# A change to a kernel

A Trainium2 kernel in raw Bass. Each change is traced through the code before it is run; then its result is given, and at the end why.

## The inputs

From the reference program:

~~~python
D_MODEL = 1024
BATCH = 1
SEQ = 1024
DEPTH = 1
GRID_W = 64
CTX_LEN = 256
N_HEADS = 8
N_KV_HEADS = 2
HEAD_DIM = 64
GROUP = N_HEADS // N_KV_HEADS
ATTN_W = N_HEADS * HEAD_DIM
KV_W = N_KV_HEADS * HEAD_DIM
WINDOW = 128
BLOCK = 128
HYENA_W = D_MODEL // 2
HYENA_ORDER = 2
FILTER_BANDS = 16
FILTER_EMB = 1 + 2 * FILTER_BANDS
FILTER_HIDDEN = 64
DECAY_TARGET = 1e-2
FAST_DECAY_PCT = 0.3
SLOW_DECAY_PCT = 1.5
ROPE_BASE = 10000.0
AXIS_ROT = HEAD_DIM // 2
N_EXPERTS = 16
EC_CAPACITY = 2
D_FF = 2048
N_BRANCHES = 2
EPS = 1e-6
NEG = -1e30
OFF_Q = 3 * HYENA_W
OFF_K = OFF_Q + ATTN_W
OFF_V = OFF_K + KV_W
OFF_G = OFF_V + KV_W
IN_W = OFF_G + N_BRANCHES * D_MODEL
kernel_name = 'hybrid_hyena_swa_ec_dit_layer'
~~~

The reference program's inputs, by name, type and shape:

~~~text
x: float32 [1, 1024, 1024]
c: float32 [1, 1024]
ctx: float32 [1, 256, 1024]
c_ctx: float32 [1024]
ada_w: float32 [1, 1024, 6144]
ada_b: float32 [1, 6144]
norm1: float32 [1, 1024]
norm2: float32 [1, 1024]
w_in: float32 [1, 1024, 4352]
conv_w: float32 [1, 3, 1536]
conv_b: float32 [1, 1536]
filt_w1: float32 [1, 33, 64]
filt_b1: float32 [1, 64]
filt_w2: float32 [1, 64, 64]
filt_b2: float32 [1, 64]
filt_w3: float32 [1, 64, 64]
filt_b3: float32 [1, 64]
filt_freq: float32 [1, 64]
filt_out: float32 [1, 64, 2048]
hyena_bias: float32 [1, 2, 512]
q_norm: float32 [1, 64]
k_norm: float32 [1, 64]
attn_sink: float32 [1, 8]
w_branch_a: float32 [1, 512, 1024]
w_branch_b: float32 [1, 512, 1024]
w_out: float32 [1, 1024, 1024]
router: float32 [1, 1024, 16]
w_gate: float32 [1, 16, 1024, 2048]
w_up: float32 [1, 16, 1024, 2048]
w_down: float32 [1, 16, 2048, 1024]
~~~

## The kernel

This version passes the check below. Parts that the changes do not touch are left out, as marked.

~~~python
from contextlib import ExitStack
import numpy as np
import concourse.bass as bass
from concourse import mybir
P = 128
D = 1024
L = 1024
LC = 256
KD = D // P
NT = L // P
NTC = LC // P
NTA = NT + NTC
# ... lines 13 to 19 left out
NH = 8
NKV = 2
HD = 64
OFF_Q = 3 * HY
OFF_G = OFF_Q + NH * HD + 2 * NKV * HD
# ... lines 25 to 40 left out
NG = NH + NKV
GRP = NH // NKV
# ... lines 43 to 73 left out
def shape_constants():
# ... lines 75 to 92 left out
    sel = np.zeros((NH, GRP, P), f)
# ... lines 94 to 99 left out
    for j in range(GRP):
        for kv in range(NKV):
            sel[NKV * j + kv, j, HD * kv:HD * kv + HD] = 1.0
    return {
        "sel": sel.reshape(NH, -1),
# ... lines 105 to 112 left out
def build(nc, A, out):
    root = ExitStack()
    with root:
        taken = []
        def sem(name):
            taken.append(nc.alloc_semaphore(name=name))
            return taken[-1]
# ... lines 120 to 123 left out
        def scope(stack):
            def sb(name, shape, dt=F32):
                return stack.enter_context(nc.sbuf_tensor(name, shape, dt))
            def ps(name, shape, dt=F32):
                return stack.enter_context(nc.psum_tensor(name, shape, dt))
            return sb, ps
        g = {"nc": nc, "sem": sem, "scope": scope, "A": A, "out": out}
        sb, _ = scope(root)
        g["z_dram"] = nc.dram_tensor("z_dram", [OFF_Q, L], F32).ap()
        g["gate_dram"] = nc.dram_tensor("gate_dram", [2 * D, L], F32).ap()
        g["yb_dram"] = nc.dram_tensor("yb_dram", [NH * HD, L], F32).ap()
        g["mb_dram"] = nc.dram_tensor("mb_dram", [D, L // 2], F32).ap()
        g["xn2_dram"] = nc.dram_tensor("xn2_dram", [L, D], F32).ap()
        g["ident"] = sb("ident", [P, P])
# ... lines 138 to 144 left out
        right, filters = ExitStack(), ExitStack()
        g["hid"] = right.enter_context(nc.sbuf_tensor("hid", [H2, L // 2], F32, side="right"))
        with ExitStack() as s12:
            sb12, _ = scope(s12)
            g["qkv"] = sb12("qkv", [P, NTA, QKV])
            g["sil"] = sb12("sil", [P, 2, KD])
            with ExitStack() as s:
                sbh, _ = scope(s)
                with ExitStack() as below:
                    g["ada"] = scope(below)[0]("ada", [P, 2 * D // 512, KD, 512])
                with ExitStack() as below:
                    g["h_parts"] = scope(below)[0]("h_parts", [P, 2, KD, LA])
                g["h_hi"] = sbh("h_hi", [P, KD, LA], F32R)
                g["h_lo"] = sbh("h_lo", [P, KD, LA], F32R)
                g["masks"] = [sbh(n, [P, P], BF16) for n in ("negI", "m_prev", "m_next")]
                g["nsink"], g["sinks"] = sbh("nsink", [P, NKV, GRP]), sbh("sinks", [P, GRP, NKV])
                with ExitStack() as below:
                    g["k_context"] = scope(below)[0]("k_context", [P, 2, NKV, LC], F32R)
                g["ub"] = sbh("ub", [P, L + 16])
                with ExitStack() as below:
                    g["q_first"] = scope(below)[0]("q_first", [P, NKV, GRP, P], F32R)
                with ExitStack() as below:
                    sbw, _ = scope(below)
                    g["hf"] = sbw("hf", [P, 3, 512])
                    g["rows1"], g["rows2"] = sbw("rows1", [80, P]), sbw("rows2", [56, P])
                with ExitStack() as below:
                    sbw, _ = scope(below)
# ... lines 172 to 177 stand in the diff
                give_back()
                right.enter_context(nc.sbuf_tensor("dft_pad", [P, 8], F32, side="right"))
                with ExitStack() as below:
                    g["tf_lo"] = below.enter_context(nc.sbuf_tensor("dft_lo", [P, TABLES, FC, LQ], F32R, side="right"))
                with ExitStack() as below:
                    g["ti"] = below.enter_context(nc.sbuf_tensor("idft_in", [P, 8, FC, LQ], F32, side="right"))
                g["tf"] = right.enter_context(nc.sbuf_tensor("dft_in", [P, TABLES, FC, LQ], F32, side="right"))
                with ExitStack() as below:
                    g["pm_hi_last"] = below.enter_context(nc.sbuf_tensor("pm_hi_last", [P, NT, 2, HC], F32R, side="right"))
                g["decay"] = filters.enter_context(nc.sbuf_tensor("decay_in", [P, NT, HY], F32, side="right"))
                g["fpm"] = filters.enter_context(nc.sbuf_tensor("fpm", [H2, ORD, 2, HY], F32, side="right"))
                g["y_out"] = filters.enter_context(nc.sbuf_tensor("y_out", [P, 2, 512], F32, side="right"))
                g["y_stored"] = [nc.alloc_semaphore(name=f"y_stored{i}") for i in range(2)]
                zeroth = attention(g)
        with ExitStack() as s:
            sby, _ = scope(s)
            with ExitStack() as below:
                sbw, _ = scope(below)
                g["wo_hi"], g["wo_lo"] = (sbw(n, [P, KD, D], F32R) for n in ("wo_hi", "wo_lo"))
            with ExitStack() as below:
                sbw, _ = scope(below)
                g["ya_r"], g["yb_r"], g["wa_lo"], g["wb_lo"] = (sbw(n, [P, NCH, D], F32R)
                                                                for n in ("ya_parts", "yb_parts", "w_a_lo", "w_b_lo"))
            with ExitStack() as below:
                sbw, _ = scope(below)
                sbw("pm_first_pad", [P, 96])
                g["pm_first"] = sbw("pm_first", [P, NT, 2, HC])
            with ExitStack() as below:
                sbw, _ = scope(below)
                sbw("pm_first_lo_pad", [P, 96])
                g["pm_first_lo"] = sbw("pm_first_lo", [P, NT, 2, HC], F32R)
            g["ya"] = sby("ya", [P, NCH, L])
            with ExitStack() as below:
                sbw, _ = scope(below)
                g["yb"], g["wa"], g["wb"] = (sbw(n, [P, NCH, D]) for n in ("yb_in", "w_a", "w_b"))
            first, then = hyena(g, right, filters)
            with ExitStack() as below:
# ... lines 215 to 217 left out
            with ExitStack() as below:
# ... lines 219 to 221 left out
            with ExitStack() as below:
# ... lines 223 to 225 left out
            g["ring"] = root.enter_context(nc.sbuf_tensor("ring", [P, RAW, 2048], F32, side="right"))
# ... lines 227 to 229 left out
        with ExitStack() as s:
            sbe, _ = scope(s)
# ... lines 232 to 234 left out
            with nc.Block() as block:
                @block.sync
                def _(sp):
# ... lines 238 to 247 left out
                def _(pe):
# ... lines 249 to 258 left out
                def _(act):
# ... lines 260 to 269 left out
                def _(pool):
# ... lines 271 to 275 left out
                def _(dve):
# ... lines 277 to 289 left out
def front(g):
    nc, sem, A = g["nc"], g["sem"], g["A"]
    ident, ones, cols1, cols2, mod = g["ident"], g["ones"], g["cols1"], g["cols2"], g["mod"]
# ... lines 293 to 303 left out
    for i, (u, _, _) in enumerate(groups):
# ... lines 305 to 311 left out
    with ExitStack() as s:
        sb, ps = g["scope"](s)
# ... lines 314 to 322 left out
        with ExitStack() as below:
            sbb, _ = g["scope"](below)
# ... lines 325 to 376 left out
        small_in, sq_ready, ssq_ready = sem("small_in"), sem("sq_ready"), sem("ssq_ready")
# ... lines 378 to 406 left out
        with nc.Block() as block:
            @block.sync
            def _(sp):
# ... lines 410 to 442 left out
                for u in range(UNITS):
                    if u == 2:
                        for t, n in ((cos, "rope_cos"), (sin, "rope_sin")):
                            sp.dma_start(t[:], A[n].rearrange("(t p) d -> p t d", p=P)).then_inc(small_in, 16)
# ... lines 447 to 454 left out
                    if u == 0:
                        for i in range(NG):
                            w_ = A["q_norm"] if i < NH else A["k_norm"]
                            sp.dma_start(wrow[:, i, :], w_[0, :].partition_broadcast(P)).then_inc(small_in, 16)
# ... lines 459 to 466 left out
            def _(pool):
                pool.memset(ident[:], 0.0).then_inc(consts, 1)
                pool.memset(ones[:], 1.0).then_inc(consts, 1)
                pool.wait_ge(consts, 2)
                pool.affine_select(out=ident[:], in_=ident[:], compare_op=ALU.not_equal, fill=1.0, base=0,
# ... lines 472 to 496 left out
            def _(act):
# ... lines 498 to 504 left out
                def high_part(u):
                    act.wait_ge(w_in[u % 2], 16 * (u // 2 + 1))
                    if u == 0:
                        for q in range(KD // 2):
                            k = slice(2 * q, 2 * q + 2)
                            act.activation(w_hi[0][:, k], w[:, 0, k], ACT.Copy).then_inc(w_hi_first, 1)
# ... lines 511 to 513 left out
                    act.activation(w_hi[u % 2][:], w[:, u % 2], ACT.Copy).then_inc(w_hi_ready, 1)
                def evacuate(i):
# ... lines 516 to 518 left out
                    if u < QKV_UNITS:
                        act.activation(qkv[:, c, UW * u:UW * u + UW], src[:, 0:UW], ACT.Copy).then_inc(evacuated, 1)
                    elif u < QKV_UNITS + HY_UNITS:
# ... lines 522 to 524 left out
                        act.activation(ub[:, 1 + 512 * h:513 + 512 * h], src, ACT.Copy).then_inc(evacuated, 1)
# ... lines 526 to 538 left out
                def turned_high(job):
                    act.wait_ge(turned, job + 1)
                    if job == FIRST_Q:
                        act.wait_ge(qn_ready, NTA)
                        for kv in range(NKV):
                            rows = head_rows(kv)
                            ins = act.activation(g["q_first"][rows, kv].rearrange("p j t -> p (j t)"), p_rows[rows, :],
                                                 ACT.Copy)
# ... lines 547 to 550 left out
                    for kv in range(NKV):
                        rows = head_rows(kv)
                        for dst, columns in key_parts(job, h_hi, rows, kv):
                            ins = act.activation(dst, bank_parts(rows)[:, columns], ACT.Copy)
                    ins.then_inc(part_hi, 1)
                    act.wait_ge(part_hi, job + 1)
                    for kv in range(NKV):
                        pairs = zip(key_parts(job, h_hi, head_rows(1 - kv), kv), key_parts(job, h_hi, head_rows(kv), kv))
                        for (dst, _), (src, _) in pairs:
                            ins = act.activation(dst, src.bitcast(F32), ACT.Copy)
# ... lines 561 to 582 left out
                for i, (h, k) in enumerate(GROUPS):
# ... lines 584 to 594 left out
                    act.activation(h_hi[:, k, a:a + n], hf[:, i % 3, :n], ACT.Copy).then_inc(hi_ready, 1)
# ... lines 596 to 627 left out
            def _(dve):
# ... lines 629 to 634 left out
                def weights_low(u):
                    dve.wait_ge(w_hi_ready, u)
                    dve.tensor_tensor(w_lo[u % 2][:], w[:, u % 2], w_hi[u % 2][:].bitcast(F32), ALU.subtract)\
# ... lines 638 to 679 left out
                def first_low(q):
                    dve.wait_ge(w_hi_first, q + 1)
                    k = slice(2 * q, 2 * q + 2)
                    dve.tensor_tensor(w_lo[0][:, k], w[:, 0, k], w_hi[0][:, k].bitcast(F32), ALU.subtract)\
# ... lines 684 to 703 left out
                def low_part(i):
# ... lines 705 to 707 left out
                    dve.tensor_tensor(h_lo[:, k, a:a + n], hf[:, i % 3, :n], h_hi[:, k, a:a + n].bitcast(F32),
                                      ALU.subtract).then_inc(lo_ready, 1)
# ... lines 710 to 741 left out
                def head_squares(i):
                    a = 0 if i < NT else NH
# ... lines 744 to 752 left out
                def norm_heads(p):
# ... lines 754 to 759 left out
                    if i < NT:
                        def pairs(t, spec):
                            return t[:, 0:NH].rearrange(spec, s=NKV, g=GRP)
                        dve.tensor_tensor(pairs(xn, "p (g s) d -> p s g d"), pairs(x, "p (s g) d -> p s g d"),
                                          pairs(r_, "p (s g) d -> p s g d"), ALU.mult)
                    dve.tensor_tensor(xn[:, NH:], x[:, NH:], r_[:, NH:], ALU.mult).then_inc(rope_step, 1)
                    rope_steps += 1
                    dve.wait_ge(rope_step, rope_steps)
                    if i >= NT:
                        dve.tensor_tensor(x[:, NH:], xn[:, NH:], wrow[:, NH:], ALU.mult).then_inc(qn_ready, 1)
# ... lines 770 to 781 left out
                    dve.tensor_tensor(x[:, :, 0:HD:2], rope[0], rope[1], ALU.subtract)
                    dve.tensor_tensor(x[:, :, 1:HD:2], rope[2], rope[3], ALU.add).then_inc(qn_ready, 1)
                def gate_rows():
# ... lines 785 to 793 left out
                    for q in range(4):
# ... lines 795 to 797 left out
                        dve.tensor_tensor(diag[:, q % 2], ident[:].unsqueeze(1).broadcast_to([P, 4, P]),
# ... lines 799 to 803 left out
                def turned_low(job):
                    dve.wait_ge(part_hi, job + 1)
                    for kv in range(NKV):
                        rows = head_rows(kv)
                        if job == FIRST_Q:
                            ins = dve.tensor_tensor(g["q_first"][head_rows(1 - kv), kv].rearrange("p j t -> p (j t)"),
                                                    p_rows[rows, :],
                                                    g["q_first"][rows, kv].rearrange("p j t -> p (j t)").bitcast(F32),
                                                    ALU.subtract)
                            continue
                        for (dst, columns), (high, _) in zip(key_parts(job, h_lo, rows, kv), key_parts(job, h_hi, rows, kv)):
                            ins = dve.tensor_tensor(dst, p_rows[rows, :].rearrange("p (c t) -> p c t", t=P)[:, columns],
                                                    high.bitcast(F32), ALU.subtract)
                    ins.then_inc(part_lo, 1)
                def zero_beside():
                    dve.wait_ge(group_done, first[QKV_UNITS])
                    dve.wait_ge(z_ready, NZ)
                    for kv in range(NKV):
# ... lines 822 to 834 left out
                for u in range(UNITS):
# ... lines 836 to 851 left out
                    if u == QKV_UNITS:
                        dve.wait_ge(small_in, 16 * (NG + 2))
# ... lines 854 to 885 left out
            def _(pe):
# ... lines 887 to 892 left out
                def turn_early(job):
# ... lines 894 to 898 left out
                    if job == FIRST_Q:
                        for j in range(GRP):
                            mm = pe.transpose(p_rows[:, P * j:P * j + P], qkv[:, 0, P * j:P * j + P], ident[:])
                    else:
                        for n, t in enumerate(KEY_TILES[job]):
                            mm = pe.transpose(p_rows[:, P * n:P * n + P], qkv[:, t, HD * NH:HD * NG], ident[:])
# ... lines 905 to 948 left out
                def turn_rows():
                    pe.wait_ge(rows_in, 48)
                    pe.wait_ge(rows2_in, 48)
                    pe.transpose(p_rows[:, 0:64], rows1[0:64], ident[0:64, 0:64])
                    pe.transpose(p_rows[:, 80:136], rows2[:], ident[0:56, 0:56]).then_inc(rows_t, 1)
                def fill(bank, count):
                    for _ in range(count):
                        pe.matmul(p_sec[:, bank, 0:P], ident[:], ident[:], start=True, stop=True)
                def turn_section(s_):
                    pe.wait_ge(section_copied, s_ + 1)
                    for c in range(4 * s_, 4 * s_ + 4):
                        mm = pe.transpose(p_mod[:, 2 * c:2 * c + 2], mod_rows[:, s_, P * (c % 4):P * (c % 4) + P],
                                          ident[0:2, 0:2])
# ... lines 962 to 965 left out
                pe.transpose(p_rows[:, 64:80], rows1[64:80], ident[64:80, 64:80]).then_inc(c_turned, 1)
# ... lines 967 to 986 left out
                def turn_tokens(i):
# ... lines 988 to 992 left out
                    for n, t in enumerate(tiles):
                        mm = pe.transpose(p_x[:, i % 3, P * n:P * n + P], x[:, t, P * k:P * k + P], ident[:])
# ... lines 995 to 1010 left out
                        turn_tokens(i)
                    project(n)
                for i in range(EARLY + 3, len(groups)):
                    project(i)
                    if i == EARLY + 4:
                        pe.wait_ge(sin_ready, 2)
                        pe.matmul(p_f[:], w3, hid[:], start=True, stop=True).then_inc(fz_ready, 1)
def inverse_root(dve, act_root, step, at, v, root, r, tmp, roots=1):
    dve.wait_ge(act_root, roots)
    dve.reciprocal(r, root).then_inc(step, 1)
    dve.wait_ge(step, at + 1)
    dve.tensor_tensor(tmp, r, r, ALU.mult).then_inc(step, 1)
    dve.wait_ge(step, at + 2)
    dve.tensor_tensor(tmp, tmp, v, ALU.mult).then_inc(step, 1)
    dve.wait_ge(step, at + 3)
    dve.tensor_scalar(tmp, tmp, -0.5, 1.5, ALU.mult, ALU.add).then_inc(step, 1)
    dve.wait_ge(step, at + 4)
    dve.tensor_tensor(r, r, tmp, ALU.mult).then_inc(step, 1)
    dve.wait_ge(step, at + 5)
def attention(g):
    nc, sem, A = g["nc"], g["sem"], g["A"]
    ident, qkv = g["ident"], g["qkv"]
    U = NT * NH
    SC = HD ** -0.5
    with ExitStack() as s:
# ... lines 1036 to 1047 stand in the diff
        o_raw = sb("o_raw", [P, 512])
        yb = g["y_out"]
        with ExitStack() as below:
            tf_hi = g["tf_hi"] = g["scope"](below)[0]("dft_hi", [P, TABLES, FC, LQ], F32R)
        fout, fpm = sb("fout", [H2, ORD, 2, HY]), g["fpm"]
# ... lines 1053 to 1059 stand in the diff
        s_done, max_ready, shift_ready, exp_ready = sem("s_done"), sem("max_ready"), sem("shift_ready"), sem("exp_ready")
        w_turned, c_turned, w_copied, c_copied = sem("w_turned"), sem("c_turned"), sem("w_copied"), sem("c_copied")
        pv_done, o_copied, yb_ready = sem("pv_done"), sem("o_copied"), sem("yb_ready")
        es0_ready, es_ready, r_step = sem("es0_ready"), sem("es_ready"), sem("r_step")
        r_turned, r_copied, r_spread = sem("r_turned"), sem("r_copied"), sem("r_spread")
        y_stored = g["y_stored"]
        def blocks(n):
            return list(range(max(0, n - 1), min(NT - 1, n + 1) + 1))
        def first_column(n):
            return 512 - P * len(blocks(n))
        def rows(kv):
            return slice(HD * kv, HD * kv + HD)
        def keys(table, kv, n):
            b = blocks(n)
            return table[:, b[0]:b[-1] + 1, L + P * kv:L + P * kv + P]
        def context(side, kv):
            return g["k_context"][:, side, kv, :]
        def values_bank(n):
            return p_w if n == NT - 1 else p_o
        def store(sp, n):
            sp.wait_ge(yb_ready, n + 1)
            for kv in range(NKV):
                dst = g["yb_dram"][HD * GRP * kv:HD * GRP * (kv + 1), P * n:P * n + P]
                sp.dma_start(dst.rearrange("(j d) t -> d j t", d=HD),
# ... lines 1084 to 1090 stand in the diff
                sp.dma_start(fout[FH * h:FH * h + FH].rearrange("h a b c -> h (a b c)"), A["filt_out"][0])\
                  .then_inc(fout_in, 16)
            sp.dma_start(g["decay"][:].rearrange("p t n -> p (t n)"), A["decay"]).then_inc(early_in, 16)
            sp.dma_start(g["tf"][:].rearrange("p m c n -> p (m c n)"), A["dft"]).then_inc(early_in, 16)
            for n in range(NT - 2):
                store(sp, n)
            sp.wait_ge(early_in, 32)
        def attention_sync_last(sp):
            for n in range(NT - 2, NT):
                store(sp, n)
        def attention_gpsimd(pool):
            pool.wait_ge(fout_in, 32)
            for z, op in ((0, ALU.add), (1, ALU.subtract)):
                pool.tensor_tensor(fpm[:, :, z, :], fout[:, :, 0, :], fout[:, :, 1, :], op).then_inc(fpm_ready, 1)
            pool.wait_ge(fpm_ready, 2)
        def output_copy(act, n):
            act.wait_ge(pv_done, n + 1)
            if n:
                act.wait_ge(yb_ready, n)
            act.activation(o_raw[:], values_bank(n)[:], ACT.Copy).then_inc(o_copied, 1)
        def attention_scalar(act):
            def q_high(n, bank):
                act.wait_ge(qk_turned, n)
                if n >= 4:
                    act.wait_ge(s_done, NH * (n - 2))
                for kv in range(NKV):
                    ins = act.activation(qS[n][rows(kv), kv].rearrange("p j t -> p (j t)"), bank[rows(kv), :],
                                         ACT.Copy)
                ins.then_inc(qk_hi, 1)
            def context_copy(u):
                n, h = divmod(u, NH)
                j, kv = divmod(h, NKV)
                act.wait_ge(c_turned, u + 1)
                if n >= 2 and h == 0:
                    act.wait_ge(pv_done, n - 1)
                act.activation(pT[n % 2][kv][:, 3:5, j, :], p_c[:, 0:LC].rearrange("p (c t) -> p c t", t=P), ACT.Copy)\
                   .then_inc(c_copied, 1)
            def sink_term(n):
                act.wait_ge(es0_ready, n + 1)
                act.activation(es[:, n % 2], es0[:, n % 2], ACT.Exp).then_inc(es_ready, 1)
            def high_table(m):
                if m == 0:
                    act.wait_ge(early_in, 32)
                    act.wait_ge(fpm_ready, 2)
                act.activation(tf_hi[:, m], tf[:, m], ACT.Copy).then_inc(table_high, 1)
# ... lines 1136 to 1141 stand in the diff
                    act.wait_ge(c_turned, u - 2)
                act.activation(probs[:, u % 3, 0:768 - a], p_s[:, u % 2, a:768], ACT.Exp, bias=nm[:, u:u + 1],
                               scale=SC, accum_out=rs[:, u:u + 1]).then_inc(exp_ready, 1)
                if u:
                    context_copy(u - 1)
                if h == 2 and n + 1 < NT:
                    q_high(n + 1, p_q)
                if h == 7:
                    sink_term(n)
                if h == 0 and n >= 2:
                    output_copy(act, n - 2)
                if 2 <= n < 2 + TABLES // 2 and h in (4, 5):
                    high_table(2 * (n - 2) + h - 4)
            context_copy(U - 1)
        def denominators(dve, n):
            dve.wait_ge(es_ready, n + 1)
            dve.wait_ge(exp_ready, NH * (n + 1))
# ... lines 1159 to 1171 stand in the diff
            if n >= 2:
                dve.wait_ge(y_stored[n % 2], 32 * (n // 2))
            dve.tensor_tensor(yb[:, n % 2], o_raw[:], p_o[:], ALU.mult).then_inc(yb_ready, 1)
        def attention_vector(dve):
            def q_low(n, bank):
                dve.wait_ge(qk_hi, n)
                for kv in range(NKV):
                    ins = dve.tensor_tensor(qS[n][rows(1 - kv), kv].rearrange("p j t -> p (j t)"), bank[rows(kv), :],
                                            qS[n][rows(kv), kv].rearrange("p j t -> p (j t)").bitcast(F32),
                                            ALU.subtract)
                ins.then_inc(qk_lo, 1)
            def shift(u):
                n, h = divmod(u, NH)
                j, kv = divmod(h, NKV)
                dve.wait_ge(s_done, u + 1)
                dve.reduce_max(mx[:, u:u + 1], p_s[:, u % 2, first_column(n):768], AX).then_inc(max_ready, 1)
                dve.wait_ge(max_ready, u + 1)
                dve.tensor_scalar(nm[:, u:u + 1], mx[:, u:u + 1], -SC, sinks[:, j, kv:kv + 1], ALU.mult, ALU.min)\
                   .then_inc(shift_ready, 1)
            def window_copy(u):
                n, h = divmod(u, NH)
                j, kv = divmod(h, NKV)
                c = len(blocks(n))
                dve.wait_ge(w_turned, u + 1)
                if n >= 2 and h == 0:
# ... lines 1197 to 1199 left out
            def sink_difference(n):
                if n >= 2:
                    dve.wait_ge(es_ready, n - 1)
                dve.wait_ge(shift_ready, NH * (n + 1))
                dve.tensor_tensor(es0[:, n % 2], nm[:, NH * n:NH * n + NH], sinks[:].rearrange("p j k -> p (j k)"),
                                  ALU.subtract).then_inc(es0_ready, 1)
            def low_table(m):
                dve.wait_ge(table_high, m + 1)
                dve.tensor_tensor(tf_lo[:, m], tf[:, m], tf_hi[:, m].bitcast(F32), ALU.subtract).then_inc(table_low, 1)
            shift(0)
            shift(1)
            for u in range(U):
                n, h = divmod(u, NH)
# ... lines 1213 to 1215 left out
                if h == 2 and n + 1 < NT:
                    q_low(n + 1, p_q)
                if h == 6:
                    sink_difference(n)
                if n >= 2 and h == 0:
                    divide(dve, n - 2)
                if n and h == 1:
                    denominators(dve, n - 1)
                if n and h == 5:
                    turned_copy(dve, n - 1)
                if 3 <= n < 3 + TABLES // 2 and h in (3, 4):
                    low_table(2 * (n - 3) + h - 3)
            dve.wait_ge(table_low, TABLES)
        def values(pe, n, part):
            b = blocks(n)
            tiles = [(i, t) for i, t in enumerate(b)] + [(3, NT), (4, NT + 1)]
            if part >= len(tiles):
                return
            if part == 0:
                pe.wait_ge(w_copied, NH * (n + 1))
                pe.wait_ge(c_copied, NH * (n + 1))
                if 0 < n < NT - 1:
                    pe.wait_ge(yb_ready, n)
            i, t = tiles[part]
            for kv in range(NKV):
                v = HD * (NG + kv)
                mm = pe.matmul(values_bank(n)[HD * kv:HD * kv + HD, :], qkv[:, t, v:v + HD],
                               pT[n % 2][kv][:, i].rearrange("p j t -> p (j t)"),
                               start=part == 0, stop=part == len(tiles) - 1)
# ... lines 1245 to 1260 stand in the diff
                for j in range(GRP):
                    mm = pe.transpose(bank[:, P * j:P * j + P], qkv[:, n, P * j:P * j + P], ident[:])
                mm.then_inc(qk_turned, 1)
            def fill(count):
                for _ in range(count):
                    pe.matmul(p_c[:], ident[:], qkv[:, 0, 0:512], start=True, stop=True)
            def scores(u):
                n, h = divmod(u, NH)
                j, kv = divmod(h, NKV)
                b, a, out = blocks(n), first_column(n), p_s[:, u % 2]
                both = qS[n][:, kv, j, :]
                near = out[:, a:512].rearrange("p (c t) -> p c t", t=P)
                if h == 0 and n:
                    pe.wait_ge(qk_lo, n)
                if u >= 2:
                    pe.wait_ge(exp_ready, u - 1)
                pe.matmul(near, both, keys(h_hi, kv, n), start=True, stop=False)
                pe.matmul(near, both, keys(h_lo, kv, n), start=False, stop=False)
                pe.matmul(out[:, 512:768], both, context(0, kv), start=True, stop=False)
                pe.matmul(out[:, 512:768], both, context(1, kv), start=False, stop=True)
                if b[0] < n:
                    mm = pe.matmul(out[:, a:a + P], negI[:], m_prev[:], start=False, stop=b[-1] == n)
                if b[-1] > n:
                    mm = pe.matmul(out[:, 512 - P:512], negI[:], m_next[:], start=False, stop=True)
                mm.then_inc(s_done, 1)
            def turn_probs(u):
                c = len(blocks(u // NH))
                pe.wait_ge(exp_ready, u + 1)
                if u:
                    pe.wait_ge(w_copied, u)
                for i in range(c):
                    mm = pe.transpose(p_w[:, P * i:P * i + P], probs[:, u % 3, P * i:P * i + P], ident[:])
                mm.then_inc(w_turned, 1)
                if u:
                    pe.wait_ge(c_copied, u)
                for i in range(NTC):
                    at = P * (c + i)
                    mm = pe.transpose(p_c[:, P * i:P * i + P], probs[:, u % 3, at:at + P], ident[:])
                mm.then_inc(c_turned, 1)
# ... lines 1300 to 1306 stand in the diff
                    scores(u + 2)
                turn_probs(u)
                if n >= 2 and h == 0:
                    spread(pe, n - 2)
                if h == 1 and n + 1 < NT:
                    if n:
                        pe.wait_ge(qk_lo, n)
                    if n >= 2:
                        pe.wait_ge(r_copied, n - 1)
                    turn_q(n + 1, p_q)
                if n and h == 5:
                    turn_r(pe, n - 1)
                if n and h >= 2:
                    values(pe, n - 1, h - 2)
        g["attention_tail"] = values, turn_r, spread, output_copy, denominators, turned_copy, divide
        g["attention_sems"] = s_done, exp_ready, c_copied, r_copied, o_copied, yb_ready, table_low, fpm_ready
    return ((attention_sync, attention_sync_last), attention_tensor, attention_scalar, attention_gpsimd,
            attention_vector)
def hyena(g, right, filters):
    with right, ExitStack() as outer:
        sbo, _ = g["scope"](outer)
        sbo("kspec_pad", [P, 96])
        with ExitStack() as below:
            sbb, _ = g["scope"](below)
            sbb("kspec_first", [P, FC, 2, 4, HC])
            g["pm_hi"] = sbb("pm_hi", [P, 2 * ORD - 1, NT, 2, HC], F32R)
        KS = sbo("kspec", [P, 2 * ORD, FC, 2, 4, HC])
        with ExitStack() as below:
            g["tf_again"] = g["scope"](below)[0]("dft_again", [P, 8, FC, LQ])
# ... lines 1336 to 1341 left out
        mm = pe.matmul(out, table[:, h, P * c:P * c + P], x[:, h], start=first and h == 0, stop=last and h == FC - 1)
# ... lines 1343 to 1346 left out
        mm = three(pe, out, hi[:, h, at], lo[:, h, at], x_hi[:, h], x_lo[:, h], first and h == 0, last and h == FC - 1)
    return mm
def spectra(g, KS):
    nc, sem, A = g["nc"], g["sem"], g["A"]
# ... lines 1351 to 1353 left out
    with ExitStack() as s:
        sb, ps = g["scope"](s)
        with ExitStack() as below:
            pm_lo = g["scope"](below)[0]("pm_lo", [P, 2, NT, 2, HC], F32R)
# ... lines 1358 to 1370 left out
        s_done, exp_ready, c_copied, r_copied, o_copied, yb_ready, table_low, fpm_ready = g["attention_sems"]
        U = NT * NH
# ... lines 1373 to 1406 left out
        def spectra_tensor(pe):
# ... lines 1408 to 1450 left out
            for part in range(2):
                values(pe, NT - 1, part)
            turn_r(pe, NT - 1)
            spread(pe, NT - 2)
            for part in range(2, 5):
                values(pe, NT - 1, part)
# ... lines 1457 to 1460 left out
            pe.wait_ge(r_copied, NT)
# ... lines 1462 to 1477 left out
        def spectra_scalar(act):
            def high_part(i, n):
                q = Q[n]
                act.wait_ge(pm_whole, 4 * i + n + 1)
                act.activation(high_at(i)[:, FC * q:FC * q + FC], pm_at(i)[:, FC * q:FC * q + FC], ACT.Copy)\
                   .then_inc(pm_high, 1)
            def even_copy(i, c):
# ... lines 1485 to 1488 left out
                act.activation(cp[:, k % 2].rearrange("p z n -> p (z n)"), pj[:, pair[j], 0], ACT.Copy).then_inc(cp_ready, 1)
# ... lines 1490 to 1506 left out
        def spectra_vector(dve):
# ... lines 1508 to 1528 left out
            def low_part(i, n):
                tiles = slice(FC * Q[n], FC * Q[n] + FC)
                dve.wait_ge(pm_high, 4 * i + n + 1)
                dve.tensor_tensor(pm_lo_at(i)[:, tiles], pm_at(i)[:, tiles], high_at(i)[:, tiles].bitcast(F32),
                                  ALU.subtract).then_inc(pm_ready, 1)
# ... lines 1534 to 1539 left out
            def even(i, c):
# ... lines 1541 to 1546 left out
                dve.tensor_tensor(half[:, k % 2, 1], cp[:, k % 2], other, ALU.subtract).then_inc(freed, 1)
            def both(i, c):
# ... lines 1549 to 1555 left out
                dve.tensor_tensor(k4[:, 1], half[:, k % 2], odd, ALU.subtract).then_inc(freed, 1)
# ... lines 1557 to 1591 left out
def convolve(g, KS):
    nc, sem, A = g["nc"], g["sem"], g["A"]
    ident, ya, tf, ti = g["ident"], g["ya"], g["tf_again"], g["ti"]
    SETS = 2 * ORD
    N = SETS * FC
    with ExitStack() as s:
        sb, ps = g["scope"](s)
# ... lines 1599 to 1674 left out
        def convolve_tensor(pe):
            def turn(i):
                if i >= 2:
                    pe.wait_ge(gated, 2 * (i - 1))
                for par in range(2):
                    for q2 in range(2):
# ... lines 1681 to 1683 left out
                        for h in range(FC):
                            for j in range(2):
                                at = 4 * P * h + 2 * q2 + par
                                to = HC * h + P * j
                                mm = pe.transpose(pj[:, n % 2, to:to + P],
                                                  ya[:, 2 * (i % 2) + j, at:at + 4 * P - 3:4], ident[:])
# ... lines 1690 to 1746 left out
        def branch_copy(act, j):
# ... lines 1748 to 1750 left out
            act.activation(staged[:], p_b[:, j % 2], ACT.Copy).then_inc(branch_read, 1)
            act.wait_ge(branch_read, j + 1)
            act.dma_start(g["mb_dram"][P * j:P * j + P, :], staged[:]).then_inc(branch_stored, 16)
        def convolve_scalar(act):
            def turned(i):
                for par in range(2):
                    for q2 in range(2):
                        n = first_bank("turn", i) + 2 * par + q2
                        act.wait_ge(filled, n + 1)
                        act.activation(ut[:, i % 2, par, q2].rearrange("p h n -> p (h n)"), pj[:, n % 2], ACT.Copy)\
                           .then_inc(emptied, 1)
            def transformed(k):
                for odd in range(2):
                    for bank in range(2):
# ... lines 1765 to 1768 left out
                        act.activation(cp[:, odd, bank], pj[:, n % 2], ACT.Copy).then_inc(emptied, 1)
# ... lines 1770 to 1800 left out
        def convolve_vector(dve):
# ... lines 1802 to 1804 left out
            def spectral(k):
# ... lines 1806 to 1808 left out
                for odd in range(2):
# ... lines 1810 to 1812 left out
                    if odd:
                        dve.tensor_tensor(half[:, 1, 1, 1], one[:, 0], other[:, 0], ALU.subtract).then_inc(step, 1)
                        dve.tensor_tensor(half[:, 1, 1, 0], one[:, 1], other[:, 1], ALU.subtract).then_inc(x_read, 1)
                    else:
                        dve.tensor_tensor(half[:, 0, 1], one, other, ALU.subtract).then_inc(x_read, 1)
# ... lines 1818 to 1824 left out
                dve.tensor_tensor(x4[:, 1], half[:, 0], half[:, 1], ALU.subtract).then_inc(step, 1)
# ... lines 1826 to 1830 left out
                dve.tensor_tensor(wa[:, 0], wa[:, 0], wa[:, 1], ALU.subtract).then_inc(step, 1)
# ... lines 1832 to 1838 left out
                dve.tensor_tensor(uv[:, 1, 0], y[:, 0, 0], y[:, 1, 0], ALU.subtract).then_inc(step, 1)
                dve.tensor_tensor(uv[:, 1, 1, 1], y[:, 0, 1, 0], y[:, 1, 1, 0], ALU.subtract).then_inc(step, 1)
                dve.tensor_tensor(uv[:, 1, 1, 0], y[:, 0, 1, 1], y[:, 1, 1, 1], ALU.subtract).then_inc(step, 1)
# ... lines 1842 to 1846 left out
                dve.tensor_tensor(spec[:, k % 2, 1], uv[:, :, 0], uv[:, :, 1], ALU.subtract).then_inc(spec_ready, 1)
# ... lines 1848 to 1859 left out
def merge(g):
    nc, sem, A = g["nc"], g["sem"], g["A"]
    ident, mod, A2, ring = g["ident"], g["mod"], g["A2"], g["ring"]
# ... lines 1863 to 1868 left out
    with ExitStack() as s:
        sb, ps = g["scope"](s)
        sb("merge_inputs", [P, 3, NCH, D])
        with ExitStack() as below:
            x_parts = g["scope"](below)[0]("x_parts", [P, NCH, 512], F32R)
# ... lines 1874 to 1879 left out
        with ExitStack() as below:
            step_half = g["scope"](below)[0]("step_half", [P, 2, D], BF16)
# ... lines 1882 to 2001 left out
        def merge_tensor(pe):
# ... lines 2003 to 2018 left out
            def spread_row(t):
# ... lines 2020 to 2022 left out
                return pe.transpose(row[:, P * t:P * t + P], first_column(t).broadcast_to([P, P]), ident[:])
# ... lines 2024 to 2029 left out
            def fill(count):
                for _ in range(count):
                    mm = pe.matmul(pj[:, 3, 0, 0:P], ident[:], ident[:], start=True, stop=True)
# ... lines 2033 to 2041 left out
            for kind, t in jobs[2:]:
# ... lines 2043 to 2079 left out
                elif kind in "hi":
# ... lines 2081 to 2085 left out
                    for n in halves:
                        pe.wait_ge(xnew_ready, 2 * t + n + 1)
                        for k in range(4):
                            mm = pe.transpose(pj[:, 2, n, P * k:P * k + P],
                                              x_new[:, t % XB, 512 * n + P * k:512 * n + P * k + P], ident[:])
# ... lines 2091 to 2105 left out
            for t in range(NT // 2):
                mm = pe.transpose(pj[0:AFF, 2, 0, P * t:P * t + P], aff[:, t, :], ident[:])
# ... lines 2108 to 2125 left out
        def merge_scalar_first(act):
# ... lines 2127 to 2129 left out
            for y, y_hi, _, c in early_parts:
                act.activation(y_hi[c], y[:, c, second], ACT.Copy).then_inc(y_high, 1)
        def merge_scalar(act):
            def out_high(k, n):
                act.activation(wo_hi[:, k, half(n)], wo[:, k, half(n)], ACT.Copy).then_inc(wo_high, 1)
            act.wait_ge(b_done, 2 * SPECTRA)
            act.wait_ge(branch_stored, 16 * KD)
            for n, (y, y_hi, _, c) in enumerate(late_parts):
                act.wait_ge(gated, min(7 + n, 8))
                act.activation(y_hi[c], y[:, c, second], ACT.Copy).then_inc(y_high, 1)
            for i in range(M):
                h, j = divmod(i, KD)
                if i < KD:
                    for w, w_hi in ((wa, wa_hi), (wb, wb_hi)):
                        act.activation(w_hi[i], w[:, :, P * i:P * i + P], ACT.Copy).then_inc(w_high, 1)
# ... lines 2145 to 2153 left out
                act.activation(mT_hi[:, j, half(h)], ta[:, i % 2], ACT.Copy).then_inc(mt_hi, 1)
# ... lines 2155 to 2165 left out
            def turned(t, n):
# ... lines 2167 to 2171 left out
                act.activation(h2[:, t % 2, 4 * n:4 * n + 4, :].rearrange("p k m -> p (k m)"), pj[:, 2, n], ACT.Copy)\
# ... lines 2173 to 2193 left out
            act.activation(spare_root[:], ident[:, 0:1], ACT.Sqrt)
# ... lines 2195 to 2201 left out
            act.activation(g["affT"], pj[0:AFF, 2, 0], ACT.Copy).then_inc(aff_copied, 1)
            act.wait_ge(aff_copied, 1)
            act.wait_ge(xn_stored[0], 16 * (NT // 2))
        def merge_gpsimd(pool):
# ... lines 2206 to 2208 left out
            for n in range(2 * KD):
# ... lines 2210 to 2215 left out
                pool.tensor_tensor(w_lo[:, :, column], w[:, :, column], w_hi[j].bitcast(F32), ALU.subtract)\
# ... lines 2217 to 2219 left out
        def merge_vector_first(dve):
            for n, (y, y_hi, y_lo, c) in enumerate(early_parts):
                dve.wait_ge(y_high, n + 1)
                dve.tensor_tensor(y_lo[c], y[:, c, second], y_hi[c].bitcast(F32), ALU.subtract).then_inc(y_low, 1)
        def merge_vector(dve):
            def out_low(k, n):
                dve.wait_ge(wo_high, NO * n + k + 1)
                dve.tensor_tensor(wo_lo[:, k, half(n)], wo[:, k, half(n)], wo_hi[:, k, half(n)].bitcast(F32),
                                  ALU.subtract).then_inc(wo_low, 1)
# ... lines 2229 to 2244 left out
            def merged_low(i):
                h, j = divmod(i, KD)
                dve.wait_ge(mt_hi, i + 1)
                dve.tensor_tensor(mT_lo[:, j, half(h)], ta[:, i % 2], mT_hi[:, j, half(h)].bitcast(F32), ALU.subtract)\
                   .then_inc(mt_lo, 1)
            for n, (y, y_hi, y_lo, c) in enumerate(late_parts):
                dve.wait_ge(y_high, NCH + n + 1)
                dve.tensor_tensor(y_lo[c], y[:, c, second], y_hi[c].bitcast(F32), ALU.subtract).then_inc(y_low, 1)
# ... lines 2253 to 2292 left out
            def exponents(t):
# ... lines 2294 to 2296 left out
                dve.tensor_scalar(lg[:, t], lg[:, t], mxl[:, t:t + 1], None, ALU.subtract).then_inc(sm_step, 1)
# ... lines 2298 to 2357 left out
            for t in range(NT):
                dve.tensor_scalar(chosen[:, t], slots, counts[:, 2, t:t + 1], float(P * (NT - 1 - t)),
                                  ALU.subtract, ALU.is_equal).then_inc(chosen_ready, 1)
# ... lines 2361 to 2366 left out
            for v in range(3):
                dve.wait_ge(parts_step, 3 + 2 * v)
                dve.tensor_copy(gate_parts[:, :, v], first_gates[:, v % 2]).then_inc(parts_step, 1)
                if v < 2:
                    dve.wait_ge(parts_step, 4 + 2 * v)
                    dve.tensor_tensor(first_gates[:, (v + 1) % 2], first_gates[:, v % 2], gate_parts[:, :, v],
                                      ALU.subtract).then_inc(parts_step, 1)
# ... lines 2374 to 2393 left out
def experts(g):
    nc, sem, A = g["nc"], g["sem"], g["A"]
    aff = g["affT"]
    ident, A2, mod, g2row = g["ident"], g["A2"], g["mod"], g["g2row"]
    idx, gate, ring, raw_in = g["idx"], g["gate"], g["ring"], g["raw_in"]
    with ExitStack() as s:
        sb, ps = g["scope"](s)
        r_hi = sb("r_hi", [P, PARTS, 2048], F32R)
        with ExitStack() as below:
            sbb, _ = g["scope"](below)
# ... lines 2404 to 2450 left out
        def experts_gpsimd(pool):
# ... lines 2452 to 2456 left out
            def add(rows, part, at):
                pool.sem_inc(pool_passed, 1)
                pool.indirect_dma_start(out=rows, in_=part, in_offset=None,
# ... lines 2460 to 2476 left out
        def experts_scalar(act):
            def high_part(e, i, before=None):
# ... lines 2479 to 2481 left out
                act.activation(r_hi[:, i % PARTS], ring[:, i % RAW], ACT.Copy).then_inc(hi_ready, 1)
            def turn_x(e, q, n, bank):
# ... lines 2484 to 2490 left out
                act.activation(x_hi[:, 4 * q:4 * q + 4, :], xf[:, q], ACT.Copy).then_inc(turn_hi, 1)
            def body(e, first, last):
                for i in range(EU):
# ... lines 2494 to 2501 left out
                    if i in TURN_AT:
# ... lines 2503 to 2508 left out
                        act.activation(a_hi[:, 4 * q:4 * q + 4, :].rearrange("p k m -> p (k m)"), p_t[:, q % 2],
                                       ACT.Copy).then_inc(turn_hi, 1)
# ... lines 2511 to 2515 left out
        def experts_vector(dve):
            def low_part(e, i):
                dve.wait_ge(hi_ready, EU * e + i + 1 - NATIVE)
                dve.tensor_tensor(r_lo[:, i % PARTS], ring[:, i % RAW], r_hi[:, i % PARTS].bitcast(F32),
                                  ALU.subtract).then_inc(lo_ready, 1)
# ... lines 2521 to 2523 left out
            def turn_x(q, n):
                dve.wait_ge(turn_hi, n + 1)
                dve.tensor_tensor(x_lo[:, 4 * q:4 * q + 4, :], xf[:, q], x_hi[:, 4 * q:4 * q + 4, :].bitcast(F32),
                                  ALU.subtract).then_inc(turn_lo, 1)
# ... lines 2528 to 2531 left out
            def activations_low(e, q):
                dve.wait_ge(turn_hi, turns(e, q))
                dve.tensor_tensor(a_lo[:, 4 * q:4 * q + 4, :].rearrange("p k m -> p (k m)"), p_t[:, q % 2],
                                  a_hi[:, 4 * q:4 * q + 4, :].rearrange("p k m -> p (k m)").bitcast(F32),
                                  ALU.subtract).then_inc(turn_lo, 1)
# ... lines 2537 to 2587 left out
            def merge_lists():
# ... lines 2589 to 2592 left out
                dve.scalar_tensor_tensor(out=apart[:], in0=second[1], scalar=float(L // 2), in1=first[1],
                                         op0=ALU.add, op1=ALU.subtract).then_inc(kept, 1)
# ... lines 2595 to 2623 left out
        def experts_tensor(pe):
            def turn_x(e, q, n, bank):
# ... lines 2626 to 2629 left out
                for k in range(4):
                    mm = pe.transpose(p_t[:, bank, P * k:P * k + P], xe[:, P * (4 * q + k):P * (4 * q + k) + P],
                                      ident[:])
                mm.then_inc(turn, 1)
            def turn_a(e, q, n):
                pe.wait_ge(au_ready, FH2 * e + q // 2 + 1)
                pe.wait_ge(turn_lo, n - 1)
                for k in range(4):
                    mm = pe.transpose(p_t[:, q % 2, P * k:P * k + P], au[:, q % 2, P * k:P * k + P], ident[:])
# ... lines 2639 to 2707 left out
            def turn_lists():
                pe.wait_ge(as_float, 1)
                pe.transpose(p_c[:, 0, 0:AFF], vals[:], ident[0:AFF, 0:AFF])
                pe.transpose(p_c[:, 0, 256:256 + AFF], idx_f[:], ident[0:AFF, 0:AFF]).then_inc(turned, 1)
# ... lines 2712 to 2716 left out
            def fill(count, columns):
                for _ in range(count):
                    pe.matmul(p_y[:, 0:columns], ident[:], ring[:, 0, 0:columns], start=True, stop=True)
# ... lines 2720 to 2742 left out
    A = {n[3:]: nc.dram_tensor(n, a.shape, mybir.dt.from_np(a.dtype), kind="ExternalInput").ap()
         for n, a in arrays.items()}
# ... lines 2745 to 2748 left out
~~~

## The check

Each version is built for the chip and then run in the instruction-level simulator with its race detector on. The run must end, and the outputs must be finite and agree with the reference within bounds. A version can fail by a data race, a semaphore race, a deadlock, NaN or inf, wrong values, a read of memory that it has not written, or a refusal by the build. The simulator fills memory that was never written with NaN and refuses most reads of bytes that still belong to an earlier tile.

## Change 1, to the kernel above

~~~diff
--- before.py
+++ after.py
@@ -172,6 +172,10 @@
                     g["wrow"] = sbw("wrow", [P, NG, HD])
                     g["cos"], g["sin"] = sbw("cos", [P, NT, ROT]), sbw("sin", [P, NT, ROT])
                     g["xn"] = sbw("xn", [P, NG, HD])
+                with ExitStack() as below:
+                    sbw, _ = scope(below)
+                    sbw("first_queries", [P, NKV * GRP * P])
+                    g["spread_parts"] = sbw("sel_parts", [2 * NH, GRP, P], F32R), sbw("r_parts", [P, 2, 2 * NH], F32R)
                 sbh("head_space", [P, 1792])
                 g["g_stored"] = [nc.alloc_semaphore(name=f"g_stored{i}") for i in range(2)]
                 front(g)
@@ -1036,12 +1040,12 @@
         sb, ps = g["scope"](s)
         sinks, (negI, m_prev, m_next) = g["sinks"], g["masks"]
         h_hi, h_lo, parts = g["h_hi"], g["h_lo"], g["h_parts"]
-        sel = sb("sel_in", [NH, GRP, P])
+        sel, sel_r, r_parts = sb("sel_in", [2 * NH, GRP, P]), *g["spread_parts"]
         qS = [g["q_first"]] + [h_hi[:, KD - 3 + (n - 1) % 3, 0:L].rearrange("p (v j t) -> p v j t", v=NKV, j=GRP)
                                for n in range(1, NT)]
         mx, nm, rs = (sb(n, [P, U]) for n in ("mx", "nm", "rs"))
         es0, es, r = (sb(n, [P, 2, NH]) for n in ("es0", "es", "r_sum"))
-        r_t = sb("r_t", [NH, 2, P])
+        r_t = sb("r_t", [2 * NH, 2, P], F32R)
         probs = parts[:, 1, KD - 3:KD, 0:640]
         pT = [[parts[:, b, 0:5, 512 * kv:512 * kv + 512].rearrange("p c (j t) -> p c j t", j=GRP) for kv in range(NKV)]
               for b in range(2)]
@@ -1053,7 +1057,7 @@
         tf, tf_lo = g["tf"], g["tf_lo"]
         p_s = ps("p_s", [P, 2, 1024])
         p_q, p_w, p_c, p_o = (ps(n, [P, 512]) for n in ("p_turned", "p_window", "p_context", "p_o"))
-        small_in = sem("sel_in")
+        small_in, sel_ready = sem("sel_in"), sem("sel_ready")
         fout_in, early_in, fpm_ready = sem("fout_in"), sem("early_in"), sem("fpm_ready")
         table_high, table_low = sem("table_high"), sem("table_low")
         qk_turned, qk_hi, qk_lo = sem("qk_turned"), sem("qk_hi"), sem("qk_lo")
@@ -1084,7 +1088,8 @@
                              yb[HD * kv:HD * kv + HD, n % 2].rearrange("d (j t) -> d j t", j=GRP))\
                   .then_inc(y_stored[n % 2], 16)
         def attention_sync(sp):
-            sp.dma_start(sel[:].rearrange("m j c -> m (j c)"), A["sel"]).then_inc(small_in, 16)
+            for part in range(2):
+                sp.dma_start(sel[NH * part:NH * part + NH].rearrange("m j c -> m (j c)"), A["sel"]).then_inc(small_in, 16)
             for i in range(2):
                 sp.wait_ge(g["g_stored"][i], 16 * G_UNITS)
             for h in range(2):
@@ -1136,6 +1141,9 @@
             for u in range(U):
                 n, h = divmod(u, NH)
                 a = first_column(n)
+                if u == 2:
+                    act.wait_ge(small_in, 32)
+                    act.activation(sel_r[:], sel[:], ACT.Copy).then_inc(sel_ready, 1)
                 act.wait_ge(shift_ready, u + 1)
                 if u >= 3:
                     act.wait_ge(w_turned, u - 2)
@@ -1159,13 +1167,18 @@
             if n >= 2:
                 dve.wait_ge(r_turned, n - 1)
             dve.tensor_tensor(r[:, n % 2], rs[:, NH * n:NH * n + NH], es[:, n % 2], ALU.add).then_inc(r_step, 1)
-            dve.wait_ge(r_step, 2 * n + 1)
+            dve.wait_ge(r_step, 4 * n + 1)
             dve.reciprocal(r[:, n % 2], r[:, n % 2]).then_inc(r_step, 1)
+            dve.wait_ge(r_step, 4 * n + 2)
+            high = r_parts[:, n % 2, 0:NH]
+            dve.tensor_copy(high, r[:, n % 2]).then_inc(r_step, 1)
+            dve.wait_ge(r_step, 4 * n + 3)
+            dve.tensor_tensor(r_parts[:, n % 2, NH:2 * NH], r[:, n % 2], high.bitcast(F32), ALU.subtract).then_inc(r_step, 1)
         def turned_copy(dve, n):
             dve.wait_ge(r_turned, n + 1)
             if n >= 2:
                 dve.wait_ge(r_spread, n - 1)
-            dve.tensor_copy(r_t[:, n % 2], p_q[0:NH, 0:P]).then_inc(r_copied, 1)
+            dve.tensor_copy(r_t[:, n % 2], p_q[0:2 * NH, 0:P]).then_inc(r_copied, 1)
         def divide(dve, n):
             dve.wait_ge(r_spread, n + 1)
             dve.wait_ge(o_copied, n + 1)
@@ -1245,16 +1258,16 @@
             if part == len(tiles) - 1:
                 mm.then_inc(pv_done, 1)
         def turn_r(pe, n):
-            pe.wait_ge(r_step, 2 * n + 2)
+            pe.wait_ge(r_step, 4 * n + 4)
             pe.wait_ge(qk_lo, min(n + 2, NT - 1))
             if n:
                 pe.wait_ge(r_copied, n)
-            pe.transpose(p_q[0:NH, 0:P], r[:, n % 2], ident[:]).then_inc(r_turned, 1)
+            pe.transpose(p_q[0:2 * NH, 0:P], r_parts[:, n % 2].bitcast(F32), ident[:]).then_inc(r_turned, 1)
         def spread(pe, n):
             pe.wait_ge(r_copied, n + 1)
             pe.wait_ge(o_copied, n + 1)
             for j in range(GRP):
-                mm = pe.matmul(p_o[:, P * j:P * j + P], sel[:, j, :], r_t[:, n % 2], start=True, stop=True)
+                mm = pe.matmul(p_o[:, P * j:P * j + P], sel_r[:, j, :], r_t[:, n % 2], start=True, stop=True)
             mm.then_inc(r_spread, 1)
         def attention_tensor(pe):
             def turn_q(n, bank):
@@ -1300,7 +1313,7 @@
             scores(0)
             scores(1)
             fill(2)
-            pe.wait_ge(small_in, 16)
+            pe.wait_ge(sel_ready, 1)
             for u in range(U):
                 n, h = divmod(u, NH)
                 if u + 2 < U:
~~~

### Trace

**Step 1. The hunks in order.**
- Hunk 1 adds an overlay in the head area: a pad `first_queries` of 1024 fp32, then `sel_parts` [16, 4, 128] and `r_parts` [128, 2, 16], both F32R.
- Hunk 2 makes `sel` 16 partitions, unpacks `sel_r, r_parts`, and makes `r_t` [16, 2, 128] F32R.
- Hunk 3 adds the semaphore `sel_ready`.
- Hunk 4 makes two DMAs of `A["sel"]`, so `small_in` reaches 32.
- Hunk 5 has ScalarE, at `u == 2`, wait for `small_in` 32, write `sel_r` and increment `sel_ready`.
- Hunk 6 changes `denominators`, which now makes four `r_step` increments per n and writes `r_parts`. `turned_copy` reads 16 rows of `p_q`.
- Hunk 7 changes `turn_r` to wait for `4 * n + 4` and transpose `r_parts`. `spread` multiplies `sel_r` by `r_t`.
- Hunk 8 has TensorE wait for `sel_ready` 1 before its `u` loop, where it waited for `small_in` 16.

**Step 2. Does the overlay fit and stay clear of `q_first`?** The pad is 1024 * 4 = 4096 bytes, which is exactly `q_first` at [P, 2, 4, 128]. `sel_parts` takes 4 * 128 * 4 = 2048 bytes and `r_parts` takes 2 * 16 * 4 = 128 bytes. The end is 6272, and `head_space` reserves 1792 * 4 = 7168. So the attention scope, opened after `head_space`, lies above it. The bytes also hold `hf[2]`, part of `rows1`, and part of `sin` and `xn`, all of them buffers of `front`, whose own `nc.Block()` ends before the attention streams run. The attention code writes `sel_r` and `r_parts` before reading them, if the waits below hold. `sel` and `r_t` keep their bytes per partition, so nothing above moves.

**Step 3. The two loads of `sel`.** `A["sel"]` is [8, 512]. Part 0 fills partitions 0 to 7 and part 1 fills 8 to 15. Each adds 16, so 32 means both have landed. The two DMAs share a semaphore, but the only waiter asks for the full total of 32, so an intermediate count does no harm. Both are issued at the top of `attention_sync`, before any wait there, so `small_in` does reach 32.

**Step 4. When is `sel_r` written, and can ScalarE get there?** The writer is:
`if u == 2:` / `act.wait_ge(small_in, 32)` / `act.activation(sel_r[:], sel[:], ACT.Copy).then_inc(sel_ready, 1)`.
The waiter is `pe.wait_ge(sel_ready, 1)`, which stands after `scores(0)`, `scores(1)` and `fill(2)` and before `for u in range(U)`. Does ScalarE reach u = 2 without anything from the TensorE loop?

TensorE by hand:
- `scores(0)`: h is 0 and n is 0, so there is no `qk_lo` wait, and u < 2 means no `exp_ready` wait. `s_done` becomes 1.
- `scores(1)`: the same, and `s_done` becomes 2.
- `fill(2)` has no wait.
- `pe.wait_ge(sel_ready, 1)` then holds the queue.

VectorE: `shift(0)` waits for `s_done` 1 and `shift(1)` for 2. Both pass, and `shift_ready` reaches 2.

ScalarE by hand:
- u = 0: the `u == 2` branch is not taken. `shift_ready` 1 is met. The Exp runs and `exp_ready` is 1. `if u:` is false, and the h tests for 2, 7, and 0 with n >= 2 are false.
- u = 1: `shift_ready` 2 is met. The Exp runs and `exp_ready` is 2. Then `if u:` holds, so `context_copy(0)` is issued, whose line is `act.wait_ge(c_turned, u + 1)`, that is `c_turned` >= 1.

**Step 5. Who raises `c_turned`?** In the attention code the only increment is the last line of `turn_probs`, `mm.then_inc(c_turned, 1)`. The name is allocated in `attention` itself, so the `c_turned` of `front` is another semaphore. The first call is `turn_probs(0)`, inside the TensorE loop at u = 0, behind `pe.wait_ge(sel_ready, 1)`.

The cycle is therefore: TensorE waits for `sel_ready` 1, which is incremented by ScalarE at u = 2. ScalarE at u = 1 waits for `c_turned` 1, which is incremented by TensorE after the `sel_ready` wait. Each engine takes its waits in stream order, so neither can pass the other.

**Step 6. Can another line break the cycle?** `sel_ready` is incremented in one place only, since the diff allocates it and names it nowhere else. The text between `scores(0)` and the loop is wholly in the diff. The ScalarE body for u = 1 is also printed whole: the diff context ends at `act.wait_ge(w_turned, u - 2)`, reached only for u >= 3, and the printed lines follow. In the passing version the TensorE wait was for a DMA count, which needed no ScalarE progress. Moving the release to ScalarE's third trip is what joins the two. The first two trips' Exp results do not help, because the blocked wait stands in ScalarE's own queue ahead of the copy. The Trainium skill on hangs lists an unsatisfiable set of semaphore waits as a usual cause, and this is that form.

**Step 7. The remaining places: the `r_step` arithmetic.** For n = 0 the sum gives 1, the reciprocal waits for 1 and gives 2, the copy waits for 2 and gives 3, and the subtraction waits for 3 and gives 4. `turn_r(0)` waits for 4. For n = 3 the waits are 13, 14 and 15, and `turn_r` waits for 16. For n = 7 they are 29, 30 and 31, and then 32. The counts agree. Reuse of slot n % 2 is held by `dve.wait_ge(r_turned, n - 1)`, which means the transpose of n - 2 has finished.

**Step 8. Operands and values.** The transpose takes fp32 [128, 16] with fp32 `ident` into `p_q[0:16, 0:128]`, within one bank. `spread` has both operands F32R with K = 16, into 128 columns of `p_o`, within one bank. Rows 0 to 7 of `r_t` hold the high parts and rows 8 to 15 the low parts. Both halves of `sel_r` hold the same 0/1 pattern, so the product sums high and low to the reciprocal. `r_t` is rounded on its copy to F32R. No operand here looks illegal, and no value looks wrong.

**Step 9. Lifetime in the tail.** `spread(pe, NT - 2)` reads `sel_r` in the spectra stream. Which spectra buffers lie over bytes 4096 to 6272 of the head area depends on lines 1358 to 1370, which are left out, so that question stays open. Execution would not reach it.

**Step 10. Weighing.** The cycle of Steps 4 to 6 is certain on every schedule and is met on the second score tile of attention, before any tail access. The open lifetime question ranks behind it. The forecast is that TensorE stops at `sel_ready`, ScalarE stops at `c_turned`, and the run never ends.

Verdict before the run: it deadlocks (chance of passing: 3 in 100).

### Result

The version deadlocked.

~~~text
DeadlockException: Deadlock detected!
simulate(): machine quiescent with 26 timeline(s) still parked — deadlock:
  core 0 I-3909: parked on SemWait { wait: SyncWait { sync_type: semaphore, id: 124, ant_name: Some("yb_ready"), wait_mode: sem_ge_imm, wait_value: Some(1), wait_reg: None }, receive_overhead_ns: 0 }
  core 0 I-4323: parked on SemWait { wait: SyncWait { sync_type: semaphore, id: 105, ant_name: Some("sel_ready"), wait_mode: sem_ge_imm, wait_value: Some(1), wait_reg: None }, receive_overhead_ns: 12 }
  core 0 I-8602: parked on SemWait { wait: SyncWait { sync_type: semaphore, id: 119, ant_name: Some("c_turned"), wait_mode: sem_ge_imm, wait_value: Some(1), wait_reg: None }, receive_overhead_ns: 8 }
[cut]
~~~

## Trying a fix

Steps 4 to 6 found it: I-4323 is TensorE at `sel_ready` 1, I-8602 is ScalarE at `c_turned` 1, and I-3909 at `yb_ready` 1 only follows. While TensorE waits before its loop, the copy must precede `context_copy(0)`; moving its branch to `u == 1` does that and keeps the single wait.

~~~diff
--- before.py
+++ after.py
@@ -1142,5 +1142,5 @@
                 n, h = divmod(u, NH)
                 a = first_column(n)
-                if u == 2:
+                if u == 1:
                     act.wait_ge(small_in, 32)
                     act.activation(sel_r[:], sel[:], ACT.Copy).then_inc(sel_ready, 1)
~~~

At the top of trip 1 ScalarE has needed only `shift_ready` 1, which follows from `scores(0)`, and `small_in` 32, whose DMAs wait for nothing. So `sel_ready` rises before any wait for `c_turned`. No space or count changes. The open risk is Step 9: the tail `spread` reads `sel_r` while left-out spectra buffers may lie over it, which the deadlock hid. That keeps the chance well below certain. Chance of passing: 77 in 100.

The patched version passed the check.

The run confirms that the copy at `u == 1` ends the cycle, and no second fault showed in the simulator; the patched version was not run on a chip. This cures the fault and keeps the whole change. TensorE still waits before its loop, though `sel_r` is first read in `spread(pe, 0)` at u = 16, so by the printed lines a wait there would serve as well. The risk named for the left-out spectra buffers did not show.

## Why change 1 failed

Each stream takes its waits in order, so a wait may stand only where the increment it needs does not depend on anything the same stream issues later. In the passing kernel the wait at this place was `pe.wait_ge(small_in, 16)`. The sync queue issues that DMA before any wait of its own, so ScalarE's progress did not matter.

The rule comes from the code. A chip would hang too, an unsatisfiable set of semaphore waits in the Trainium skill on hangs (not run).

The trace in hindsight. The forecast of the trace was right, and by the true cause. Steps 4 to 6 decided it: the hand run of u = 0 and u = 1 on ScalarE, then the search for the first increment of `c_turned`. Recounted: the pad is 4096 bytes, the overlay ends at 6272 of 7168, and `r_step` reaches 4, 16 and 32 after n = 0, 3 and 7. Step 2's mention of `sin` rests on `ROT`, whose value is not printed. Step 9 left open what lies over `sel_r` in the tail, for want of printed lines; the patched version keeps that layout and passes, which settles it for the simulator. The trace named no second fault, and none showed.

To carry over. When a wait is added or moved to another engine's increment, check that the engine can reach the instruction that makes the increment without anything the waiting engine issues after the wait.
